# Streaming encoder step: cache, index-key and bias loads moved to the GpSimd DMA queue, key and value stores put on the agenda, and the band mask fill moved

A Trainium2 kernel in Tile, reviewed for correctness before it was run.

## The reference

~~~python
import jax, jax.numpy as jnp
from jax import lax
import numpy as np
D_MODEL = 1024
BATCH = 1
SEQ = 256
DEPTH = 2
DEC_BATCH = 1
DEC_SEQ = 64
PAST_LEN = 256
CHUNK = 64
HEAD_DIM = 64
A_HEADS = D_MODEL // (2 * HEAD_DIM)
B_HEADS = D_MODEL // (2 * HEAD_DIM)
A_WIDTH = A_HEADS * HEAD_DIM
B_WIDTH = B_HEADS * HEAD_DIM
MIX_WIDTH = A_WIDTH + B_WIDTH
A_PAST_CHUNKS = 8
A_PAST = A_PAST_CHUNKS * CHUNK
A_BAND = A_PAST + CHUNK
REL_CLIP = 128
N_REL = 2 * REL_CLIP + 1
IDX_HEADS = 8
IDX_DIM = 64
TOPK_MAX = 256
Q_BLOCK = CHUNK
ROPE_THETA = 10000.0
D_FF = 4 * D_MODEL
LN_EPS = 1e-5
DN_ALPHA = (2 * DEPTH) ** 0.25
DN_BETA = (8 * DEPTH) ** -0.25
IN_SIZES = (A_WIDTH, A_WIDTH, A_WIDTH, B_WIDTH, B_WIDTH, B_WIDTH, IDX_HEADS * IDX_DIM, IDX_DIM, IDX_HEADS)
IN_WIDTH = 3 * A_WIDTH + 3 * B_WIDTH + IDX_HEADS * IDX_DIM + IDX_DIM + IDX_HEADS
kernel_name = 'hybrid_chunkband_dsa_streaming_encoder_step'
def layer_norm(x, g, b):
    xf = x.astype(jnp.float32)
    mu = jnp.mean(xf, -1, keepdims=True)
    var = jnp.mean(jnp.square(xf - mu), -1, keepdims=True)
    y = (xf - mu) * lax.rsqrt(var + LN_EPS)
    return (y * g.astype(jnp.float32) + b.astype(jnp.float32)).astype(x.dtype)
def rope(x, pos):
    half = x.shape[-1] // 2
    inv = ROPE_THETA ** (-jnp.arange(half, dtype=jnp.float32) / half)
    ang = pos.astype(jnp.float32)[:, None] * inv[None, :]
    shp = (pos.shape[0],) + (1,) * (x.ndim - 3) + (half,)
    cos = jnp.cos(ang).reshape(shp)
    sin = jnp.sin(ang).reshape(shp)
    xf = x.astype(jnp.float32)
    x1, x2 = xf[..., :half], xf[..., half:]
    return jnp.concatenate([x1 * cos - x2 * sin, x2 * cos + x1 * sin], -1).astype(x.dtype)
def project(x, w_in, pos):
    bsz, t = x.shape[0], x.shape[1]
    h = jnp.einsum('btd,de->bte', x, w_in)
    cuts = np.cumsum(IN_SIZES)[:-1].tolist()
    qa, ka, va, qb, kb, vb, qi, ki, wi = jnp.split(h, cuts, axis=-1)
    qa = qa.reshape(bsz, t, A_HEADS, HEAD_DIM)
    ka = ka.reshape(bsz, t, A_HEADS, HEAD_DIM)
    va = va.reshape(bsz, t, A_HEADS, HEAD_DIM)
    qb = rope(qb.reshape(bsz, t, B_HEADS, HEAD_DIM), pos)
    kb = rope(kb.reshape(bsz, t, B_HEADS, HEAD_DIM), pos)
    vb = vb.reshape(bsz, t, B_HEADS, HEAD_DIM)
    qi = rope(qi.reshape(bsz, t, IDX_HEADS, IDX_DIM), pos)
    ki = rope(ki, pos)
    wi = wi * (IDX_HEADS * IDX_DIM) ** -0.5
    return qa, ka, va, qb, kb, vb, qi, ki, wi
def band_bias(table, n_q, n_past):
    dist = jnp.arange(n_q)[:, None] + n_past - jnp.arange(n_past + n_q)[None, :]
    idx = jnp.clip(dist, -REL_CLIP, REL_CLIP) + REL_CLIP
    return table[:, idx].astype(jnp.float32)
def band_attention_prompt(q, k, v, table):
    bsz, s_len, nh, hd = q.shape
    nc = s_len // CHUNK
    pad = jnp.zeros((bsz, A_PAST, nh, hd), k.dtype)
    kp = jnp.concatenate([pad, k], 1)
    vp = jnp.concatenate([pad, v], 1)
    bias = band_bias(table, CHUNK, A_PAST)
    qc = q.reshape(bsz, nc, CHUNK, nh, hd).transpose(1, 0, 2, 3, 4)
    scale = hd ** -0.5
    def one_chunk(args):
        c, qblk = args
        start = c * CHUNK
        kb = lax.dynamic_slice_in_dim(kp, start, A_BAND, axis=1)
        vb = lax.dynamic_slice_in_dim(vp, start, A_BAND, axis=1)
        s = jnp.einsum('bqhd,bkhd->bhqk', qblk, kb, preferred_element_type=jnp.float32) * scale + bias
        kpos = start - A_PAST + jnp.arange(A_BAND)
        s = jnp.where(kpos[None, None, None, :] >= 0, s, -jnp.inf)
        p = jax.nn.softmax(s, axis=-1).astype(vb.dtype)
        return jnp.einsum('bhqk,bkhd->bqhd', p, vb)
    o = lax.map(one_chunk, (jnp.arange(nc), qc))
    return o.transpose(1, 0, 2, 3, 4).reshape(bsz, s_len, nh * hd)
def band_attention_step(q, k_new, v_new, k_cache, v_cache, table):
    bsz, t, nh, hd = q.shape
    p_len = k_cache.shape[1]
    kk = jnp.concatenate([k_cache, k_new], 1)
    vv = jnp.concatenate([v_cache, v_new], 1)
    bias = band_bias(table, t, p_len)
    s = jnp.einsum('bqhd,bkhd->bhqk', q, kk, preferred_element_type=jnp.float32) * hd ** -0.5 + bias
    p = jax.nn.softmax(s, axis=-1).astype(vv.dtype)
    return jnp.einsum('bhqk,bkhd->bqhd', p, vv).reshape(bsz, t, nh * hd)
def sparse_attend(q, k, v, qi, w, ki, q_pos, k_pos, topk):
    adm = (k_pos[None, :] // CHUNK) <= (q_pos[:, None] // CHUNK)
    dots = jnp.einsum('qhd,ld->qhl', qi, ki, preferred_element_type=jnp.float32)
    score = jnp.einsum('qh,qhl->ql', w.astype(jnp.float32), jax.nn.relu(dots))
    score = jnp.where(adm, score, -jnp.inf)
    _, idx = lax.top_k(score, topk)
    valid = jnp.take_along_axis(adm, idx, axis=1)
    kg = k[idx]
    vg = v[idx]
    s = jnp.einsum('qhd,qkhd->qhk', q, kg, preferred_element_type=jnp.float32) * q.shape[-1] ** -0.5
    s = jnp.where(valid[:, None, :], s, -jnp.inf)
    p = jax.nn.softmax(s, axis=-1).astype(vg.dtype)
    return jnp.einsum('qhk,qkhd->qhd', p, vg)
def sparse_attention_prompt(q, k, v, qi, w, ki, pos, topk):
    bsz, s_len, nh, hd = q.shape
    nb = s_len // Q_BLOCK
    pos_blk = pos.reshape(nb, Q_BLOCK)
    def per_seq(args):
        qs, ks, vs, qis, ws, kis = args
        def per_block(a):
            bq, bqi, bw, bpos = a
            return sparse_attend(bq, ks, vs, bqi, bw, kis, bpos, pos, topk)
        o = lax.map(per_block, (qs.reshape(nb, Q_BLOCK, nh, hd),
                                qis.reshape(nb, Q_BLOCK, IDX_HEADS, IDX_DIM),
                                ws.reshape(nb, Q_BLOCK, IDX_HEADS), pos_blk))
        return o.reshape(s_len, nh * hd)
    return lax.map(per_seq, (q, k, v, qi, w, ki))
def sparse_attention_step(q, k_new, v_new, qi, w, ki_new, k_cache, v_cache, ki_cache, topk):
    bsz, t, nh, hd = q.shape
    p_len = k_cache.shape[1]
    kk = jnp.concatenate([k_cache, k_new], 1)
    vv = jnp.concatenate([v_cache, v_new], 1)
    kki = jnp.concatenate([ki_cache, ki_new], 1)
    q_pos = p_len + jnp.arange(t)
    k_pos = jnp.arange(p_len + t)
    def per_seq(args):
        qs, ks, vs, qis, ws, kis = args
        return sparse_attend(qs, ks, vs, qis, ws, kis, q_pos, k_pos, topk)
    o = lax.map(per_seq, (q, kk, vv, qi, w, kki))
    return o.reshape(bsz, t, nh * hd)
def post_sublayers(x, oa, ob, w_out, ln1_g, ln1_b, w_up, w_down, ln2_g, ln2_b):
    mix = jnp.einsum('bte,ed->btd', jnp.concatenate([oa, ob], -1), w_out)
    x = layer_norm(DN_ALPHA * x + mix, ln1_g, ln1_b)
    hid = jnp.square(jax.nn.relu(jnp.einsum('btd,df->btf', x, w_up)))
    ff = jnp.einsum('btf,fd->btd', hid, w_down)
    return layer_norm(DN_ALPHA * x + ff, ln2_g, ln2_b)
def setup_inputs(seed: int = 0) -> dict:
    key = jax.random.key(seed)
    ks = jax.random.split(key, 20)
    f32 = jnp.float32
    a_keep = min(A_PAST, PAST_LEN)
    x_prompt = jax.random.normal(ks[0], (BATCH, SEQ, D_MODEL), f32)
    x_sample = jax.random.normal(ks[1], (DEC_BATCH, DEC_SEQ, D_MODEL), f32)
    cache_a_k = jax.random.normal(ks[2], (DEPTH, DEC_BATCH, a_keep, A_HEADS, HEAD_DIM), f32)
    cache_a_v = jax.random.normal(ks[3], (DEPTH, DEC_BATCH, a_keep, A_HEADS, HEAD_DIM), f32) * DN_BETA
    cache_b_k = jax.random.normal(ks[4], (DEPTH, DEC_BATCH, PAST_LEN, B_HEADS, HEAD_DIM), f32)
    cache_b_v = jax.random.normal(ks[5], (DEPTH, DEC_BATCH, PAST_LEN, B_HEADS, HEAD_DIM), f32) * DN_BETA
    cache_b_kidx = jax.random.normal(ks[6], (DEPTH, DEC_BATCH, PAST_LEN, IDX_DIM), f32)
    v_a0 = 2 * A_WIDTH
    v_b0 = 3 * A_WIDTH + 2 * B_WIDTH
    col_scale = jnp.ones((IN_WIDTH,), f32).at[v_a0:v_a0 + A_WIDTH].set(DN_BETA).at[v_b0:v_b0 + B_WIDTH].set(DN_BETA)
    w_in = jax.random.normal(ks[7], (DEPTH, D_MODEL, IN_WIDTH), f32) * D_MODEL ** -0.5 * col_scale
    rel_bias = jax.random.normal(ks[8], (DEPTH, A_HEADS, N_REL), f32) * 0.5
    w_out = jax.random.normal(ks[9], (DEPTH, MIX_WIDTH, D_MODEL), f32) * MIX_WIDTH ** -0.5 * DN_BETA
    ln1_g = 1.0 + 0.05 * jax.random.normal(ks[10], (DEPTH, D_MODEL), f32)
    ln1_b = 0.02 * jax.random.normal(ks[11], (DEPTH, D_MODEL), f32)
    w_up = jax.random.normal(ks[12], (DEPTH, D_MODEL, D_FF), f32) * D_MODEL ** -0.5 * DN_BETA
    w_down = jax.random.normal(ks[13], (DEPTH, D_FF, D_MODEL), f32) * D_FF ** -0.5 * DN_BETA
    ln2_g = 1.0 + 0.05 * jax.random.normal(ks[14], (DEPTH, D_MODEL), f32)
    ln2_b = 0.02 * jax.random.normal(ks[15], (DEPTH, D_MODEL), f32)
    return {'x_prompt': x_prompt, 'x_sample': x_sample,
            'cache_a_k': cache_a_k, 'cache_a_v': cache_a_v,
            'cache_b_k': cache_b_k, 'cache_b_v': cache_b_v, 'cache_b_kidx': cache_b_kidx,
            'w_in': w_in, 'rel_bias': rel_bias, 'w_out': w_out,
            'ln1_g': ln1_g, 'ln1_b': ln1_b, 'w_up': w_up, 'w_down': w_down,
            'ln2_g': ln2_g, 'ln2_b': ln2_b}
def reference(x_prompt, x_sample, cache_a_k, cache_a_v, cache_b_k, cache_b_v, cache_b_kidx,
              w_in, rel_bias, w_out, ln1_g, ln1_b, w_up, w_down, ln2_g, ln2_b):
    s_len = x_prompt.shape[1]
    t_len = x_sample.shape[1]
    p_len = cache_b_k.shape[2]
    pos_p = jnp.arange(s_len)
    pos_s = p_len + jnp.arange(t_len)
    topk_p = min(TOPK_MAX, s_len // 4)
    topk_s = min(TOPK_MAX, (p_len + t_len) // 4)
    keep_a = min(A_PAST, s_len)
    xp, xs = x_prompt, x_sample
    ak_p, av_p, bk_p, bv_p, bi_p = [], [], [], [], []
    ak_s, av_s, bk_s, bv_s, bi_s = [], [], [], [], []
    for l in range(DEPTH):
        qa, ka, va, qb, kb, vb, qi, ki, wi = project(xp, w_in[l], pos_p)
        oa = band_attention_prompt(qa, ka, va, rel_bias[l])
        ob = sparse_attention_prompt(qb, kb, vb, qi, wi, ki, pos_p, topk_p)
        xp = post_sublayers(xp, oa, ob, w_out[l], ln1_g[l], ln1_b[l], w_up[l], w_down[l], ln2_g[l], ln2_b[l])
        ak_p.append(ka[:, s_len - keep_a:])
        av_p.append(va[:, s_len - keep_a:])
        bk_p.append(kb)
        bv_p.append(vb)
        bi_p.append(ki)
        qa, ka, va, qb, kb, vb, qi, ki, wi = project(xs, w_in[l], pos_s)
        oa = band_attention_step(qa, ka, va, cache_a_k[l], cache_a_v[l], rel_bias[l])
        ob = sparse_attention_step(qb, kb, vb, qi, wi, ki, cache_b_k[l], cache_b_v[l], cache_b_kidx[l], topk_s)
        xs = post_sublayers(xs, oa, ob, w_out[l], ln1_g[l], ln1_b[l], w_up[l], w_down[l], ln2_g[l], ln2_b[l])
        ak_s.append(ka)
        av_s.append(va)
        bk_s.append(kb)
        bv_s.append(vb)
        bi_s.append(ki)
    return (xp, xs,
            jnp.stack(ak_p), jnp.stack(av_p), jnp.stack(bk_p), jnp.stack(bv_p), jnp.stack(bi_p),
            jnp.stack(ak_s), jnp.stack(av_s), jnp.stack(bk_s), jnp.stack(bv_s), jnp.stack(bi_s))
_drawn_inputs = setup_inputs
def setup_inputs(seed=0):
    import zlib
    import numpy as np
    out = dict(_drawn_inputs(seed))
    spreads = {}
    factors = {'cache_a_k': 4.623, 'cache_a_v': 3.633, 'rel_bias': 4.458}
    for name, (base, spread) in spreads.items():
        noise = np.random.default_rng([zlib.crc32(name.encode()), seed]).standard_normal(out[name].shape)
        drawn = base * np.exp(spread * noise) if base else spread * noise
        out[name] = __import__('jax').numpy.asarray(drawn.astype(out[name].dtype))
    for name, factor in factors.items():
        out[name] = (out[name] * factor).astype(out[name].dtype)
    return out
~~~

## The kernel before

This version passed the check below.

~~~python
from contextlib import ExitStack
from functools import partial
import numpy as np
import concourse.bass as bass
import concourse.tile as tile
from concourse import mybir
from concourse._compat import with_exitstack
from concourse.masks import make_identity
F32 = mybir.dt.float32
F32R = mybir.dt.float32r
AF = mybir.ActivationFunctionType
ALU = mybir.AluOpType
P = 128
DEPTH = 2
D = 1024
KD = D // P
TP = 256
TS = 64
T = TP + TS
TX = T + 2
HD = 64
NPAIR = 4
NKEY = 320
PAST = 256
DFF = 4096
NF = DFF // P
ALPHA = (2 * DEPTH) ** 0.25
EPS = 1e-5
WI_SCALE = float(np.float32((8 * 64) ** -0.5))
NEG = -1.0e30
TAKEN = -3.0e38
BARRED = -1.0e38
N_UNIT = 67
N_FIRST = 3
FIRST_W = 72 + 2 * P
N_DIST = 447
AHEAD = 4
N_DEFER = 7
N_OUTER = 2
N_SIDE = 4
N_WARM = 6
N_TAIL = 4
TOKENS = slice(0, P), slice(P, 2 * P), slice(T - P, T)
WAIT = [{"lo": 3.4, "rope": 4.6, "scores": 3.4, "peaks": 0.0, "exps": 1.0, "normalise": 5.6, "turn": 3.0,
         "output": 2.0, "finish": 4.0, "value": 5.2, "keys": 6.0, "dots": 10.8, "clip": 0.0, "weigh": 0.2,
         "pick": 4.0, "a": 5.8, "measure": 6.6, "hidden": 4.4, "na": 3, "nb": 1, "pa": 0, "pb": 1, "turn_a": 8.2,
         "apply": 2.6, "renew": 6.2, "renew2": 1.2},
        {"lo": 3.4, "rope": 6.6, "scores": 5.6, "peaks": 0.0, "exps": 2.6, "normalise": 4.2, "turn": 25.8,
         "output": 3.8, "finish": 3.2, "value": 9.2, "keys": 3.0, "dots": 2.8, "clip": 0.0, "weigh": 2.8,
         "pick": 2.2, "a": 0.0, "measure": 3.2, "hidden": 4.0, "na": 2, "nb": 0, "pa": 0, "pb": 0, "turn_a": 5.0,
         "apply": 2.2, "renew": 8.6, "renew2": 1.2}]
IN_NAMES = ["ki0 qi0 qi3 qi2 qi1 qa0 qa1 va2 ka0 va1 ka1 va3 va0 ka3 qa3 ka2 qa2 qb0 kb0 qb3 kb3 qb1 kb1 kb2 qb2 "
            "vb2 vb3 vb1 vb0",
            "va1 va3 va2 va0 qa1 ka1 ka0 qa0 ki0 qi2 qi1 qi0 kb3 qi3 kb1 qa2 ka2 ka3 qa3 kb0 qb2 kb2 qb1 qb0 qb3 "
            "vb1 vb2 vb3 vb0"]
W_IN_ORDER = [[(n[:2], int(n[2])) for n in names.split()] for names in IN_NAMES]
W_IN_AT = {"qa": 0, "ka": 512, "va": 1024, "qb": 1536, "kb": 2048, "vb": 2560, "qi": 3072}
KI_AT = 3584
N_IN = len(W_IN_ORDER[0])
LAYER_UNITS = N_IN + 8 + 32 + 32
OUT_K_ORDER = list(range(8))
NEXT = 3 * 0.136
HALVES = [(h, slice(64 * h, 64 * h + 64)) for h in range(2)]
@with_exitstack
def encoder_step(ctx: ExitStack, tc: tile.TileContext, a: dict):
    nc = tc.nc
    ctx.enter_context(tc.manual_schedule())
    const = ctx.enter_context(tc.tile_pool(name="const", bufs=1))
    sb = ctx.enter_context(tc.tile_pool(name="sb", bufs=1))
    ps = ctx.enter_context(tc.tile_pool(name="ps", bufs=1, space=bass.MemoryType.PSUM))
    def ct(shape, name, dt=F32):
        return const.tile(shape, dt, name=name, tag=name)
    uid = [0]
    def st(shape, tag, bufs, dt=F32):
        uid[0] += 1
        return sb.tile(shape, dt, name=f"{tag}_{uid[0]}", tag=tag, bufs=bufs)
    def acc(tag, bufs):
        uid[0] += 1
        return ps.tile([P, 512], F32, name=f"{tag}_{uid[0]}", tag=tag, bufs=bufs)
    def main_acc():
        return acc("mm", 8 - N_SIDE)
    held = [0]
    def side_banks(n, fn, *args):
        if held[0] + n > N_SIDE:
            later(NEXT, fn, *args)
            return None
        held[0] += n
        return [acc("at", N_SIDE) for _ in range(n)]
    def release(n):
        held[0] -= n
    def unit(dt=F32, w=T):
        return st([P, 3 * P], "u", N_UNIT, dt)[:, :w]
    def temp(tag, bufs):
        return st([P, T], tag, bufs)
    clock = [0.0]
    agenda = []
    def later(dt, fn, *args):
        agenda.append((clock[0] + dt, len(agenda), fn, args))
    def advance(dt):
        clock[0] += dt
        while agenda:
            i = min(range(len(agenda)), key=lambda i: agenda[i][0])
            if agenda[i][0] > clock[0]:
                break
            _, _, fn, args = agenda.pop(i)
            fn(*args)
    def flush():
        while agenda:
            advance(NEXT)
    units = []
    for i in range(DEPTH):
        at_ki = W_IN_ORDER[i].index(("ki", 0))
        units += [(i, None if s == at_ki else s - (s > at_ki)) for s in range(LAYER_UNITS)]
    raw = {}
    split = {}
    at = {"raw": 0, "split": 0}
    def load_raw(i):
        l, c = units[i]
        if c is None:
            t = st([P, 2, KD, P], "raw", 2)
            nc.sync.dma_start(t[:, 0, :, :72], a["w_ki"][l])
            raw[i] = t[:, 0, :, :72]
        elif c % 2 == 0:
            t = st([P, 2, KD, P], "raw", 2)
            if i == N_FIRST:
                for n in range(2):
                    nc.sync.dma_start(t[:, n], a["w_all"][l, c // 2, :, n])
            else:
                nc.sync.dma_start(t, a["w_all"][l, c // 2])
            raw[i] = t[:, 0]
            raw[i + 1] = t[:, 1]
    def need_raw(upto):
        while at["raw"] <= min(upto, len(units) - 1):
            load_raw(at["raw"])
            at["raw"] += 1
    def prefetch(upto):
        while at["split"] <= min(upto, len(units) - 1):
            i = at["split"]
            while i not in raw:
                advance(NEXT)
            w = raw.pop(i)
            n = w.shape[2]
            hi = st([P, KD, P], "wh", 5, F32R)[:, :, :n]
            lo = st([P, KD, P], "wl", 5, F32R)[:, :, :n]
            nc.scalar.activation(hi, w, AF.Copy)
            split[i] = (hi, lo)
            at["split"] += 1
            later(WAIT[l]["lo"], split_rest, i, hi, lo, w)
    def split_rest(i, hi, lo, w):
        nc.vector.tensor_tensor(lo, w, hi.bitcast(F32), op=ALU.subtract)
        whole.add(i)
        if units[i][1] is None or units[i][1] % 2:
            need_raw(i + 3)
    def until(ready):
        while not ready():
            advance(NEXT)
    def mm3(out, i, k, xh, xl, first, last):
        until(lambda: i in whole)
        hi, lo = split[i]
        nc.tensor.matmul(out, hi[:, k], xh, start=first, stop=False)
        nc.tensor.matmul(out, hi[:, k], xl, start=False, stop=False)
        nc.tensor.matmul(out, lo[:, k], xh, start=False, stop=last)
        advance(NEXT)
    x = ct([P, KD, T], "x")
    ident = ct([P, P], "ident")
    mean_w = ct([P, P], "mean_w")
    eps = ct([P, 1], "eps")
    rope = ct([P, 4, T], "rope")
    ln = ct([P, DEPTH, 4, KD], "ln")
    nc.gpsimd.memset(mean_w, -1.0 / D)
    xs = [(unit(F32R), unit(F32R)) for _ in range(KD)]
    fw = [unit(w=FIRST_W) for _ in range(KD)]
    fh, fl = st([P, KD, FIRST_W], "rh", 1, F32R), st([P, KD, FIRST_W], "rl", 1, F32R)
    for i, (c0, c1) in enumerate(((0, 72), (72, 72 + P), (72 + P, FIRST_W))):
        split[i] = fh[:, :, c0:c1], fl[:, :, c0:c1]
    at["raw"], at["split"] = N_FIRST, N_FIRST
    whole = set(range(N_FIRST))
    cuts = [slice(0, 1), slice(1, 2)] + [slice(k, k + 2) for k in range(2, KD, 2)]
    for k in range(2):
        nc.scalar.dma_start(fw[k], a["w_first"][:, k])
    for g in cuts:
        nc.sync.dma_start(x[:, g], a["xT"][:, g])
        for k in range(max(g.start, 2), g.stop):
            nc.sync.dma_start(fw[k], a["w_first"][:, k])
    need_raw(3)
    nc.sync.dma_start(rope, a["rope"])
    need_raw(5)
    nc.sync.dma_start(ln, a["ln"])
    make_identity(nc, ident)
    nc.gpsimd.memset(eps, EPS)
    warm = main_acc()
    for _ in range(N_WARM):
        nc.tensor.matmul(warm[:, :P], mean_w, mean_w, start=True, stop=True)
    for k in range(KD):
        nc.scalar.activation(xs[k][0], x[:, k], AF.Copy)
        if k == 0:
            nc.vector.tensor_copy(fh[:, k], fw[k])
        else:
            nc.scalar.activation(fh[:, k], fw[k], AF.Copy)
        nc.vector.tensor_tensor(xs[k][1], x[:, k], xs[k][0].bitcast(F32), op=ALU.subtract)
        nc.vector.tensor_tensor(fl[:, k], fw[k], fh[:, k].bitcast(F32), op=ALU.subtract)
    fresh = set(range(KD))
    rh, rl = [st([P, KD, FIRST_W], t, 1, F32R)[:, :, :TX] for t in ("rh", "rl")]
    stats = []
    def project(i, defer, *uses):
        prefetch(i + len(uses) - 1 + AHEAD)
        accs = []
        for n in range(len(uses)):
            accs.append(main_acc()[:split[i + n][0].shape[2]])
        for k in range(KD):
            until(lambda: k in (norm.ready if defer else fresh))
            if i == 0:
                for part, of in ((0, 0), (0, 1), (1, 0)):
                    for n, p in enumerate(accs):
                        nc.tensor.matmul(p[:, :T], split[n][part][:, k], xs[k][of], start=k == 0 and part + of == 0,
                                         stop=k == KD - 1 and part == 1)
                advance(N_FIRST * NEXT)
                continue
            for n, p in enumerate(accs):
                if defer:
                    mm3(p[:, :TX], i + n, k, rh[:, k], rl[:, k], k == 0, k == KD - 1)
                else:
                    mm3(p[:, :T], i + n, k, *xs[k], k == 0, k == KD - 1)
        def settle(p, use):
            if not stats:
                later(NEXT, settle, p, use)
                return
            n = p.shape[0]
            mu, rstd = stats
            c, u = st([P, 1], "c", 6)[:n], temp("z", 3)[:n]
            nc.vector.scalar_tensor_tensor(u, mu[:n], p[:, T:T + 1], p[:, :T], op0=ALU.mult, op1=ALU.add)
            nc.vector.tensor_copy(c, p[:, T + 1:TX])
            nc.vector.tensor_tensor(u, u, rstd[:n], op=ALU.mult)
            later(NEXT, use, (u, c))
        for p, use in zip(accs, uses):
            if defer:
                settle(p, use)
            else:
                use((p[:, :T], None))
    def evacuate(dst, src, scale=1.0):
        s, b = src
        if b is None:
            nc.scalar.activation(dst, s, AF.Copy, scale=scale)
        elif scale != 1.0:
            nc.vector.tensor_scalar(dst, s, b, scale, op0=ALU.add, op1=ALU.mult)
        else:
            nc.scalar.activation(dst, s, AF.Identity, bias=b, scale=scale)
    def swap(dst, src):
        for q in range(4):
            nc.scalar.activation(dst[32 * q:32 * q + 32], src[32 * (q ^ 1):32 * (q ^ 1) + 32], AF.Copy)
    def rotate(t, f, sw, c):
        nc.vector.tensor_tensor(t, f, rope[:, c], op=ALU.mult)
        nc.vector.tensor_tensor(sw, sw, rope[:, c + 1], op=ALU.mult)
        nc.vector.tensor_tensor(t, t, sw, op=ALU.add)
    def roped(t, src, c, out, then):
        f, sw = unit(), unit()
        evacuate(f, src)
        swap(sw, f)
        def turn():
            rotate(t, f, sw, c)
            if out is not None:
                nc.sync.dma_start(out, t)
            then()
        later(WAIT[l]["rope"], turn)
    def value(v, src, out, then):
        f = unit()
        evacuate(f, src)
        nc.sync.dma_start(out, f)
        def turn():
            got = side_banks(1, turn)
            if not got:
                return
            pt = got[0]
            release(1)
            for c, n in ((0, P), (1, P), (2, TS)):
                nc.tensor.transpose(pt[:n, c * P:(c + 1) * P], f[:, c * P:c * P + n], ident)
            nc.scalar.activation(v[:, 0:2], pt[:, 0:2 * P].rearrange("p (c d) -> p c d", c=2), AF.Copy)
            nc.scalar.activation(v[:TS, 2], pt[:TS, 2 * P:3 * P], AF.Copy)
            then()
        later(WAIT[l]["value"], turn)
    def bias_tiles(l, j):
        e = a["rel"]
        bp, bs = [unit(w=3 * P) for _ in range(2)], unit()
        for h in range(2):
            off = e.offset + (l * 8 + 2 * j + h) * N_DIST
            for dst, at0, n, m in ((bp[h][:, 0:P], 192, P, P), (bp[h][:, P:], 64, P, 2 * P),
                                   (bs[64 * h:64 * h + 64], 0, TS, NKEY)):
                nc.sync.dma_start(dst, bass.AP(tensor=e.tensor, offset=off + at0, ap=[[1, n], [1, m]]))
            nc.gpsimd.memset(bp[h][64:P, 64:P], NEG)
            nc.gpsimd.memset(bp[h][64:P, 5 * 64:6 * 64], NEG)
        return bp, bs
    def sample_blocks(f, at, keep):
        other = f[:, (at + 64 if keep == 0 else at - 64):][:, :64]
        here = f[:, at:at + 64]
        mine, rest = HALVES[keep][1], HALVES[1 - keep][1]
        nc.gpsimd.tensor_copy(other[rest], here[rest])
        nc.gpsimd.memset(here[rest], 0.0)
        nc.gpsimd.memset(other[mine], 0.0)
    class Pair:
        def __init__(self, l, br, j, add):
            self.qf, self.k, self.v = unit(w=3 * P), unit(), unit(w=3 * P).rearrange("p (c d) -> p c d", c=3)
            self.o = unit(F32R), unit(F32R)
            self.flip = br == "a"
            self.q = self.qf[:, 64:] if self.flip else self.qf[:, :T]
            self.qs = self.qf[:, :P] if self.flip else self.qf[:, 2 * P:]
            nc.gpsimd.memset(self.v[TS:, 2], 0.0)
            self.add = add
            self.kc, self.vc = unit(w=PAST), unit(w=PAST).rearrange("p (c d) -> p c d", c=2)
            nc.sync.dma_start(self.kc, a["kc" + br][l, j])
            nc.sync.dma_start(self.vc, a["vc" + br][l, j])
            self.cols = (slice(192, T), slice(64, 192), slice(0, 64)) if self.flip else (
                slice(0, P), slice(P, 2 * P), slice(TP, T))
            self.have = set()
            self.done = False
        def got(self, what):
            self.have.add(what)
            if what == "q":
                sample_blocks(self.qf, 64 if self.flip else 2 * P, 1 if self.flip else 0)
            if what in "qk" and {"q", "k"} <= self.have:
                later(WAIT[l]["scores"], self.scores)
            if {"v", "p"} <= self.have:
                later(WAIT[l]["output"], self.output)
        def scores(self):
            if not self.add:
                later(NEXT, self.scores)
                return
            q, k = self.q, self.k
            t0, t1, ts = self.cols
            banks = side_banks(3, self.scores)
            if not banks:
                return
            for t, c0, c1 in ((t0, 0, P), (t1, P, 3 * P)):
                for h, r in HALVES:
                    nc.tensor.matmul(banks[h][:, c0:c1], q[r, t], k[r, 0:c1 - c0], start=True, stop=True)
            for keys, c0, c1 in ((self.kc, 0, PAST), (k[:, TP:T], PAST, NKEY)):
                nc.tensor.matmul(banks[2][:, c0:c1], self.qs, keys, start=True, stop=True)
            later(WAIT[l]["peaks"], self.peaks, banks)
        def peaks(self, banks):
            add_p, add_s = self.add
            self.sp = [unit(w=3 * P) for _ in range(2)]
            self.ss = unit()
            self.mx, self.sums = st([P, 5], "mx", 3), st([P, 5], "sums", 3)
            self.parts = []
            for h in range(2):
                for c0, c1 in ((0, P), (P, 3 * P)):
                    self.parts.append((self.sp[h][:, c0:c1], banks[h][:, c0:c1], add_p[h][:, c0:c1]))
            self.parts.append((self.ss, banks[2][:, :NKEY], add_s))
            for i, (dst, s, add) in enumerate(self.parts):
                nc.vector.tensor_tensor_reduce(dst, s, add, scale=1.0, scalar=-3.0e38, op0=ALU.add, op1=ALU.max,
                                               accum_out=self.mx[:, i:i + 1])
            release(3)
            nc.vector.tensor_scalar(self.mx, self.mx, -1.0, None, op0=ALU.mult)
            later(WAIT[l]["exps"], self.exps)
        def exps(self):
            for i, (p, _, _) in enumerate(self.parts):
                nc.scalar.activation(p, p, AF.Exp, bias=self.mx[:, i:i + 1], scale=1.0,
                                     accum_out=self.sums[:, i:i + 1])
            later(WAIT[l]["normalise"], self.normalise)
        def normalise(self):
            nc.vector.reciprocal(self.sums, self.sums)
            for i, (p, _, _) in enumerate(self.parts):
                if i < WAIT[l]["na" if self.flip else "nb"]:
                    nc.scalar.activation(p, p, AF.Copy, scale=self.sums[:, i:i + 1])
                else:
                    nc.vector.tensor_scalar(p, p, self.sums[:, i:i + 1], None, op0=ALU.mult)
            later(WAIT[l]["turn_a" if self.flip else "turn"], self.turn)
        def turn(self):
            banks = side_banks(3, self.turn)
            if not banks:
                return
            release(3)
            self.pt = []
            for h, (p, t) in enumerate(zip((*self.sp, self.ss), banks)):
                pt = unit(w=3 * P)
                if h == 2:
                    nc.gpsimd.memset(pt[TS:, 2 * P:], 0.0)
                for c, n in ((0, P), (1, P), (2, P if h < 2 else TS)):
                    nc.tensor.transpose(t[:n, c * P:(c + 1) * P], p[:, c * P:c * P + n], ident)
                if h < WAIT[l]["pa" if self.flip else "pb"]:
                    nc.vector.tensor_copy(pt, t[:, :3 * P])
                elif h < 2:
                    nc.scalar.activation(pt, t[:, :3 * P], AF.Copy)
                else:
                    nc.scalar.activation(pt[:, :2 * P], t[:, :2 * P], AF.Copy)
                    nc.scalar.activation(pt[:TS, 2 * P:], t[:TS, 2 * P:3 * P], AF.Copy)
                self.pt.append(pt)
            self.got("p")
        def output(self):
            t0, t1, ts = self.cols
            got = side_banks(1, self.output)
            if not got:
                return
            v, vc, pt, p = self.v, self.vc, self.pt, got[0]
            for t, c, n, first, last in ((t0, 0, 0, True, True), (t1, 0, 1, True, False), (t1, 1, 2, False, True)):
                for h, r in HALVES:
                    nc.tensor.matmul(p[r, t], v[:, c, r], pt[h][:, n * P:(n + 1) * P], start=first, stop=last)
            for c, vals in enumerate((vc[:, 0], vc[:, 1], v[:, 2])):
                for h, r in HALVES:
                    nc.tensor.matmul(p[r, ts], vals[:, r], pt[2][:, c * P + 64 * h:c * P + 64 * h + 64],
                                     start=c == 0, stop=c == 2)
            later(WAIT[l]["finish"], self.finish, p)
        def finish(self, p):
            pv = p[:, T - 1::-1] if self.flip else p[:, :T]
            nc.scalar.activation(self.o[0], pv, AF.Copy)
            nc.vector.tensor_tensor(self.o[1], pv, self.o[0].bitcast(F32), op=ALU.subtract)
            release(1)
            self.done = True
    class Index:
        def __init__(self, l):
            self.l = l
            self.qf = [unit(w=3 * P) for _ in range(4)]
            self.q = [q[:, :T] for q in self.qf]
            self.kx = unit(w=PAST)
            nc.sync.dma_start(self.kx, a["kidx"][l])
            self.mask = []
            self.k = self.w = None
            self.weighed = 0
        def keys(self, src):
            self.kw, self.kd, self.sw = unit(), unit(), unit()
            evacuate(self.kw[:72], src)
            for h in range(2):
                nc.scalar.activation(self.kd[64 * h:64 * h + 64], self.kw[0:64], AF.Copy)
            swap(self.sw, self.kd)
            later(WAIT[l]["keys"], self.turn)
        def turn(self):
            self.k = unit()
            rotate(self.k, self.kd, self.sw, 0)
            nc.sync.dma_start(a["o_ki"][self.l], self.k[0:64])
            self.weights()
        def weights(self):
            got = side_banks(1, self.weights)
            if not got:
                return
            release(1)
            kw, pw = self.kw, got[0]
            i8 = ident[64:72, 64:72]
            for c in range(2):
                nc.tensor.matmul(pw[:, 8 * c:8 * c + 8], kw[64:72, c * P:(c + 1) * P], i8, start=True, stop=True)
            for h, r in HALVES:
                nc.tensor.matmul(pw[r, 16:20], kw[64:72, TP:T], i8[:, h::2], start=True, stop=True)
            self.w = st([P, 20], "wi", 1)
            nc.vector.tensor_scalar(self.w, pw[:, 0:20], WI_SCALE, None, op0=ALU.mult)
            self.sp, self.ss = unit(w=3 * P), unit()
            self.cuts = ((self.sp, 0, P), (self.sp, P, 3 * P), (self.ss, 0, NKEY))
        def got(self, j):
            sample_blocks(self.qf[j], 2 * P, 0)
            later(WAIT[l]["dots"], self.dots, j)
        def dots(self, j):
            if self.k is None:
                later(NEXT, self.dots, j)
                return
            q, k = self.q[j], self.k
            banks = side_banks(3, self.dots, j)
            if not banks:
                return
            for c0, c1, t in ((0, P, slice(0, P)), (P, 3 * P, slice(P, 2 * P))):
                for h, r in HALVES:
                    nc.tensor.matmul(banks[h][:, c0:c1], q[r, t], k[r, 0:c1 - c0], start=True, stop=True)
            for keys, c0, c1 in ((self.kx, 0, PAST), (k[:, TP:T], PAST, NKEY)):
                nc.tensor.matmul(banks[2][:, c0:c1], self.qf[j][:, 2 * P:], keys, start=True, stop=True)
            later(WAIT[l]["clip"], self.clip, j, banks)
        def clip(self, j, banks):
            parts = [unit(w=3 * P), unit(w=3 * P), unit()]
            for r, p in zip(parts, banks):
                nc.scalar.activation(r, p[:, :r.shape[1]], AF.Relu)
            release(3)
            later(WAIT[l]["weigh"], self.weigh, j, parts)
        def weigh(self, j, parts):
            if self.w is None:
                later(NEXT, self.weigh, j, parts)
                return
            for h in range(2):
                for i in range(3 if h == 0 else 2):
                    sc, c0, c1 = self.cuts[i]
                    n = 8 * i + (j if i == 2 else 2 * j + h)
                    w, r = self.w[:, n:n + 1], parts[2 if i == 2 else h][:, c0:c1]
                    if self.weighed == 0 and h == 0:
                        nc.vector.tensor_scalar(sc[:, c0:c1], r, w, None, op0=ALU.mult)
                    else:
                        nc.vector.scalar_tensor_tensor(sc[:, c0:c1], r, w, sc[:, c0:c1], op0=ALU.mult, op1=ALU.add)
            self.weighed += 1
            if self.weighed == 4:
                nc.vector.memset(self.sp[0:64, 64:P], BARRED)
                nc.vector.memset(self.sp[0:64, 5 * 64:6 * 64], BARRED)
                other = unit()
                for h, r in HALVES:
                    nc.scalar.activation(other[r], self.ss[64 - 64 * h:128 - 64 * h], AF.Copy)
                later(NEXT, self.fold, other)
        def fold(self, other):
            nc.vector.tensor_tensor(self.ss, self.ss, other, op=ALU.add)
            self.pick(0)
        def pick(self, n):
            now = [c for c, rounds in zip(self.cuts, (8, 8, 10)) if n < rounds]
            tops = [st([P, 8], "m8", 4) for _ in now]
            for m8, (sc, c0, c1) in zip(tops, now):
                nc.vector.max(m8, sc[:, c0:c1])
            for m8, (sc, c0, c1) in zip(tops, now):
                nc.vector.match_replace(out=sc[:, c0:c1], in_to_replace=m8, in_values=sc[:, c0:c1], imm_value=TAKEN)
            if n < 9:
                later(WAIT[l]["pick"], self.pick, n + 1)
                return
            for sc in (self.sp, self.ss):
                nc.vector.tensor_scalar(sc, sc, -2.0e38, NEG, op0=ALU.is_gt, op1=ALU.mult)
            self.mask += [(self.sp, self.sp), self.ss]
    class Norm:
        def __init__(self, l, which, ahead):
            self.g, self.b = ln[:, l, 2 * which], ln[:, l, 2 * which + 1]
            self.ahead = ahead
            self.s1, self.s2 = temp("s1", 1), temp("s2", 1)
            self.left = KD
            self.ready = set()
            self.done = set()
            if ahead:
                gb = ln[:, l, 2 * which:2 * which + 2].rearrange("p a k -> p k a")
                nc.scalar.activation(rh[:, :, T:TX], gb, AF.Copy)
                nc.vector.tensor_tensor(rl[:, :, T:TX], gb, rh[:, :, T:TX].bitcast(F32), op=ALU.subtract)
        def add(self, m, psum):
            r = x[:, m]
            nc.vector.scalar_tensor_tensor(r, r, ALPHA, psum, op0=ALU.mult, op1=ALU.add)
            if self.ahead:
                nc.scalar.activation(rh[:, m, :T], r, AF.Copy, scale=self.g[:, m:m + 1])
            sq = self.s2 if self.left == KD and m == 0 else temp("sq", 2)
            nc.scalar.activation(sq, r, AF.Square)
            later(NEXT, self.sum, m, sq)
        def sum(self, m, sq):
            r = x[:, m]
            if self.ahead:
                nc.vector.scalar_tensor_tensor(rl[:, m, :T], r, self.g[:, m:m + 1], rh[:, m, :T].bitcast(F32),
                                               op0=ALU.mult, op1=ALU.subtract)
            self.ready.add(m)
            if self.left == KD:
                nc.vector.tensor_copy(self.s1, r)
            else:
                nc.vector.tensor_tensor(self.s1, self.s1, r, op=ALU.add)
                nc.vector.tensor_tensor(self.s2, self.s2, sq, op=ALU.add)
            self.left -= 1
            if self.ahead and not self.left:
                later(WAIT[l]["measure"], self.measure)
        def measure(self):
            got = side_banks(2, self.measure)
            if not got:
                return
            release(2)
            pm, pe = got
            nc.tensor.matmul(pm[:, :T], mean_w, self.s1, start=True, stop=True)
            nc.tensor.matmul(pe[:, :T], mean_w, self.s2, start=True, stop=True)
            self.mu, self.rstd = temp("mu", 1), temp("rstd", 1)
            nc.scalar.activation(self.rstd, pm[:, :T], AF.Square)
            nc.scalar.activation(self.mu, pm[:, :T], AF.Copy)
            nc.vector.tensor_tensor(self.rstd, pe[:, :T], self.rstd, op=ALU.add)
            nc.scalar.activation(self.rstd, self.rstd, AF.Sqrt, bias=eps, scale=-1.0)
            nc.vector.reciprocal(self.rstd, self.rstd)
            stats[:] = [self.mu, self.rstd]
        def apply(self, k, to=None):
            r = x[:, k:k + 2]
            for s, op in ((self.mu, ALU.add), (self.rstd, ALU.mult)):
                nc.vector.tensor_tensor(r, r, s[:, None].to_broadcast([P, 2, T]), op=op)
            later(WAIT[l]["apply"], self.scale, k, to)
        def scale(self, k0, to):
            for k in (k0, k0 + 1):
                g, b = self.g[:, k:k + 1], self.b[:, k:k + 1]
                nc.scalar.activation(x[:, k], x[:, k], AF.Identity, bias=b, scale=g)
                self.done.add(k)
            if to is not None:
                for k in (k0, k0 + 1):
                    nc.scalar.activation(to[k][0], x[:, k], AF.Copy)
                later(WAIT[l]["apply"], self.rest, k0, to)
        def rest(self, k0, to):
            for k in (k0, k0 + 1):
                nc.vector.tensor_tensor(to[k][1], x[:, k], to[k][0].bitcast(F32), op=ALU.subtract)
                fresh.add(k)
    class LastNorm(Norm):
        def __init__(self, l, which):
            super().__init__(l, which, False)
            self.rg = st([P, KD, FIRST_W], "rh", 1)[:, :, :T]
            self.g_row = st([P, KD, FIRST_W], "rl", 1)[0:1, 0:4].rearrange("p k t -> p (k t)")[:, :D]
            nc.sync.dma_start(self.g_row, a["g_last"])
            self.ones = unit(w=P)
            nc.gpsimd.memset(self.ones, 1.0)
        def add(self, m, psum):
            if m < KD - 1:
                super().add(m, psum)
            else:
                self.finish(psum)
        def sum(self, m, sq):
            super().sum(m, sq)
            nc.scalar.activation(self.rg[:, m], x[:, m], AF.Copy, scale=self.g[:, m:m + 1])
        def finish(self, psum):
            m, g, b, rg = KD - 1, self.g, self.b, self.rg
            r, sq = x[:, m], temp("sq", 2)
            on_pe = range(N_TAIL)
            pc, pm, pr = side_banks(3, None)
            banks = {}
            def centre(k, part):
                if part == 0:
                    banks[k] = main_acc()[:, :T]
                    nc.tensor.matmul(banks[k], ident, rg[:, k], start=True, stop=False)
                else:
                    nc.tensor.matmul(banks[k], self.g_row[:, k * P:(k + 1) * P], mu, start=False, stop=True)
            def gather(c0, part, first=False, last=False):
                for i, t in enumerate(TOKENS):
                    nc.tensor.matmul(pc[:, c0 + i:c0 + i + 1], part[:, t], mean_w[:, 0:1], start=first and i == 0,
                                     stop=last and i == 2)
            gather(3, self.s2, first=True)
            centre(0, 0)
            nc.vector.scalar_tensor_tensor(r, r, ALPHA, psum, op0=ALU.mult, op1=ALU.add)
            nc.scalar.activation(sq, r, AF.Square)
            nc.vector.tensor_tensor(self.s1, self.s1, r, op=ALU.add)
            gather(0, self.s1)
            gather(3, sq, last=True)
            nc.tensor.matmul(pm[:, :T], mean_w, self.s1, start=True, stop=True)
            mu, w, v = temp("mu", 1)[0:1], st([P, 3], "mx", 3), st([P, 3], "sums", 3)
            nc.scalar.activation(w, pc[:, 0:3], AF.Square)
            nc.scalar.activation(rg[:, m], r, AF.Copy, scale=g[:, m:m + 1])
            nc.vector.tensor_tensor(v, pc[:, 3:6], w, op=ALU.add)
            nc.scalar.activation(v, v, AF.Sqrt, bias=eps, scale=-1.0)
            nc.scalar.activation(mu, pm[0:1, :T], AF.Copy)
            off_pe = [k for k in range(KD) if k not in on_pe]
            def take_mean(k):
                nc.vector.scalar_tensor_tensor(rg[:, k], pm[:, :T], g[:, k:k + 1], rg[:, k], op0=ALU.mult, op1=ALU.add)
            nc.vector.reciprocal(v, v)
            d = temp("rstd", 1)
            nc.vector.tensor_tensor(d[:, :2 * P].rearrange("p (c d) -> p c d", c=2),
                                    ident[:, None].to_broadcast([P, 2, P]),
                                    v[:, 0:2, None].to_broadcast([P, 2, P]), op=ALU.mult)
            nc.scalar.activation(d[:, 2 * P:T], ident[:, 64:P], AF.Copy, scale=v[:, 2:3])
            for k in off_pe:
                take_mean(k)
            centre(1, 0)
            nc.tensor.matmul(pr[:, :T], self.ones, d, start=True, stop=True)
            centre(0, 1)
            centre(1, 1)
            for k in on_pe[2:]:
                centre(k, 0)
                centre(k, 1)
            rstd = temp("sq", 2)
            nc.scalar.activation(rstd, pr[:, :T], AF.Copy)
            for k in off_pe + list(on_pe):
                pair = (banks[k], rstd) if k in banks else (rg[:, k], pr[:, :T])
                nc.vector.tensor_tensor(x[:, k], *pair, op=ALU.mult)
                nc.scalar.activation(x[:, k], x[:, k], AF.Identity, bias=b[:, k:k + 1])
                nc.sync.dma_start(a["o_y"][:, k], x[:, k])
            release(3)
    norm = None
    for l in range(DEPTH):
        base = l * LAYER_UNITS
        index = Index(l)
        pairs = {}
        def take(name, j, src):
            if name == "ki":
                index.keys(src)
            elif name == "qi":
                roped(index.q[j], src, 0, None, lambda: index.got(j))
            else:
                p, kind, br = pairs[name[1], j], name[0], name[1]
                if kind == "v":
                    value(p.v, src, a["o_" + name][l, j], lambda: p.got("v"))
                elif br == "b":
                    roped(getattr(p, kind), src, 2 if kind == "q" else 0, a["o_kb"][l, j] if kind == "k" else None,
                          lambda: p.got(kind))
                elif kind == "q":
                    evacuate(p.q, (src[0][:, T - 1::-1], src[1]), scale=HD ** -0.5)
                    later(WAIT[l]["a"] - WAIT[l]["scores"] if kind == "k" else 0, p.got, kind)
                else:
                    evacuate(p.k, src)
                    nc.sync.dma_start(a["o_ka"][l, j], p.k)
                    later(WAIT[l]["a"] - WAIT[l]["scores"] if kind == "k" else 0, p.got, kind)
        uses = []
        for s, (name, j) in enumerate(W_IN_ORDER[l]):
            br = name[1]
            if name[1] in "ab" and (br, j) not in pairs:
                pairs[br, j] = Pair(l, br, j, bias_tiles(l, j) if br == "a" else index.mask)
            uses.append(partial(take, name, j))
            if l > 0 or s > N_FIRST - 2:
                project(base + s + 1 - len(uses), l > 0 and s < N_DEFER, *uses)
                uses = []
        wo = base + N_IN
        stats.clear()
        norm = Norm(l, 0, True)
        prefetch(wo + AHEAD)
        accs = [main_acc() for _ in range(N_OUTER)]
        order = [pairs["ab"[k // 4], k % 4] for k in OUT_K_ORDER]
        for i, k in enumerate(OUT_K_ORDER):
            until(lambda: order[i].done)
            for m in range(N_OUTER):
                mm3(accs[m][:, :T], wo + m, k, *order[i].o, i == 0, i == KD - 1)
        for m in range(KD):
            if m < N_OUTER:
                p = accs[m]
            else:
                prefetch(wo + m + AHEAD)
                p = main_acc()
                for i, k in enumerate(OUT_K_ORDER):
                    mm3(p[:, :T], wo + m, k, *order[i].o, i == 0, i == KD - 1)
            norm.add(m, p[:, :T])
        hid = {}
        def hidden(f, src):
            u, b = src
            hh, hl = unit(F32R), unit(F32R)
            nc.scalar.activation(u, u, AF.Relu, bias=b)
            nc.scalar.activation(hh, u, AF.Square)
            later(WAIT[l]["hidden"], hidden_rest, f, u, hh, hl)
        def hidden_rest(f, u, hh, hl):
            h = temp("h", 2)
            nc.vector.tensor_tensor(h, u, u, op=ALU.mult)
            nc.vector.tensor_tensor(hl, h, hh.bitcast(F32), op=ALU.subtract)
            hid[f] = hh, hl
        project(wo + KD, True, partial(hidden, 0), partial(hidden, 1))
        for f in range(2, NF):
            project(wo + KD + f, True, partial(hidden, f))
        wd = wo + KD + NF
        final = l == DEPTH - 1
        before = norm
        for m in range(KD):
            if m % 2 == 0:
                later(2.0, before.apply, m)
            p = main_acc()
            for c in range(4):
                prefetch(wd + 4 * m + c + AHEAD)
                for k in range(KD):
                    until(lambda: KD * c + k in hid)
                    mm3(p[:, :T], wd + 4 * m + c, k, *hid[KD * c + k], c + k == 0, c == 3 and k == KD - 1)
            if m == 0:
                norm = LastNorm(l, 1) if final else Norm(l, 1, True)
                stats.clear()
            until(lambda: m in before.done)
            norm.add(m, p[:, :T])
        if not final:
            fresh.clear()
            xs = [(unit(F32R), unit(F32R)) for _ in range(KD)]
            def renew(k, norm=norm, to=xs):
                if stats:
                    norm.apply(k, to)
                else:
                    later(NEXT, renew, k)
            for k in range(0, KD, 2):
                later(WAIT[l]["renew"] + WAIT[l]["renew2"] * k, renew, k)
    flush()
def rope_tables():
    half = HD // 2
    inv = np.float32(10000.0) ** (-np.arange(half, dtype=np.float32) / np.float32(half))
    ang = np.arange(T, dtype=np.float32)[None, :] * inv.astype(np.float32)[:, None]
    c, s = np.cos(ang).astype(np.float32), np.sin(ang).astype(np.float32)
    cos = np.concatenate([c, c, c, c], 0)
    sin = np.concatenate([-s, s, -s, s], 0)
    scale = np.float32(HD ** -0.5)
    return np.ascontiguousarray(np.stack([cos, sin, cos * scale, sin * scale], 1))
def lay_out(i):
    c = np.ascontiguousarray
    xt = np.concatenate([i["x_prompt"][0], i["x_sample"][0]], 0)
    out = {"xT": c(xt.T.reshape(KD, P, T).transpose(1, 0, 2)), "rope": rope_tables()}
    w = i["w_in"].reshape(DEPTH, KD, P, -1)
    out["w_ki"] = c(w[:, :, :, KI_AT:KI_AT + 72].transpose(0, 2, 1, 3))
    def blocks(w, starts):
        b = np.stack([w[:, :, :, s:s + P] for s in starts], 1)
        return b.transpose(0, 1, 3, 2, 4)
    starts = [[W_IN_AT[n] + P * j for n, j in order if n != "ki"] for order in W_IN_ORDER]
    parts = [np.concatenate([blocks(w[l:l + 1], starts[l]) for l in range(DEPTH)])]
    parts.append(blocks(i["w_out"].reshape(DEPTH, KD, P, D), range(0, D, P)))
    parts.append(blocks(i["w_up"].reshape(DEPTH, KD, P, DFF), range(0, DFF, P)))
    wd = i["w_down"].reshape(DEPTH, 4, KD, P, KD, P).transpose(0, 4, 1, 3, 2, 5)
    parts.append(wd.reshape(DEPTH, 32, P, KD, P))
    wa = np.concatenate(parts, 1)
    out["w_all"] = c(wa.reshape(DEPTH, 50, 2, P, KD, P).transpose(0, 1, 3, 2, 4, 5))
    out["w_first"] = c(np.concatenate([out["w_ki"][0], out["w_all"][0, 0, :, 0], out["w_all"][0, 0, :, 1]], 2))
    for br in "ab":
        k = i[f"cache_{br}_k"][:, 0]
        out["kc" + br] = c(k.reshape(DEPTH, PAST, NPAIR, P).transpose(0, 2, 3, 1))
        v = i[f"cache_{br}_v"][:, 0]
        out["vc" + br] = c(v.reshape(DEPTH, 2, P, NPAIR, P).transpose(0, 3, 2, 1, 4))
    ki = i["cache_b_kidx"][:, 0].transpose(0, 2, 1)
    out["kidx"] = c(np.concatenate([ki, ki], 1))
    r = i["rel_bias"]
    out["rel"] = c(np.concatenate([np.repeat(r[:, :, 256:], N_DIST - 256, 2), r[:, :, :0:-1]], 2))
    lns = np.stack([i["ln1_g"], i["ln1_b"], i["ln2_g"], i["ln2_b"]], 1)
    out["g_last"] = c(i["ln2_g"][DEPTH - 1:])
    out["ln"] = c(lns.reshape(DEPTH, 4, KD, P).transpose(3, 0, 1, 2))
    return out
_OUTS = {
    "o_y": (P, KD, T),
    "o_ka": (DEPTH, NPAIR, P, T), "o_va": (DEPTH, NPAIR, P, T),
    "o_kb": (DEPTH, NPAIR, P, T), "o_vb": (DEPTH, NPAIR, P, T),
    "o_ki": (DEPTH, HD, T),
}
def kernel(**inputs):
    import concourse.bacc as bacc
    from concourse.bass_utils import run_bass_kernel_spmd
    arrays = lay_out({k: np.asarray(v) for k, v in inputs.items()})
    nc = bacc.Bacc("TRN2", target_bir_lowering=False, num_devices=1)
    aps = {}
    for name, v in arrays.items():
        aps[name] = nc.dram_tensor(name, v.shape, mybir.dt.from_np(v.dtype), kind="ExternalInput").ap()
    for name, shape in _OUTS.items():
        aps[name] = nc.dram_tensor(name, shape, F32, kind="ExternalOutput").ap()
    with tile.TileContext(nc) as tc:
        encoder_step(tc, aps)
    r = run_bass_kernel_spmd(nc, [arrays], core_ids=[0]).results[0]
    c = np.ascontiguousarray
    y = np.asarray(r["o_y"]).transpose(1, 0, 2).reshape(D, T).T
    out = [c(y[None, :TP]), c(y[None, TP:])]
    heads = {}
    for n in ("ka", "va", "kb", "vb"):
        heads[n] = np.asarray(r["o_" + n]).reshape(DEPTH, 8, HD, T).transpose(0, 3, 1, 2)[:, None]
    heads["ki"] = np.asarray(r["o_ki"]).transpose(0, 2, 1)[:, None]
    order = ("ka", "va", "kb", "vb", "ki")
    return tuple(out + [c(heads[n][:, :, :TP]) for n in order] + [c(heads[n][:, :, TP:]) for n in order])
~~~

## The change

The change takes traffic off the SP queue so that weight loads are not held up behind other transfers. Bias tiles, K/V caches and cached index keys are now loaded with `nc.gpsimd.dma_start`, and key and value stores go through `put`, which traces each store `STORE` = 10 µs of model time after its data exists. The `NEG` fills of the bias tiles move from `bias_tiles` to `Pair.scores`, so GpSimd does not wait for a bias load right after issuing it.

~~~diff
--- before.py
+++ after.py
@@ -39,8 +39,9 @@
 N_OUTER = 2
 N_SIDE = 4
 N_WARM = 6
 N_TAIL = 4
+STORE = 10.0
 TOKENS = slice(0, P), slice(P, 2 * P), slice(T - P, T)
 WAIT = [{"lo": 3.4, "rope": 4.6, "scores": 3.4, "peaks": 0.0, "exps": 1.0, "normalise": 5.6, "turn": 3.0,
          "output": 2.0, "finish": 4.0, "value": 5.2, "keys": 6.0, "dots": 10.8, "clip": 0.0, "weigh": 0.2,
          "pick": 4.0, "a": 5.8, "measure": 6.6, "hidden": 4.4, "na": 3, "nb": 1, "pa": 0, "pb": 1, "turn_a": 8.2,
@@ -103,8 +104,10 @@
             if agenda[i][0] > clock[0]:
                 break
             _, _, fn, args = agenda.pop(i)
             fn(*args)
+    def put(out, t):
+        later(STORE, nc.sync.dma_start, out, t)
     def flush():
         while agenda:
             advance(NEXT)
     units = []
@@ -258,15 +261,15 @@
         swap(sw, f)
         def turn():
             rotate(t, f, sw, c)
             if out is not None:
-                nc.sync.dma_start(out, t)
+                put(out, t)
             then()
         later(WAIT[l]["rope"], turn)
     def value(v, src, out, then):
         f = unit()
         evacuate(f, src)
-        nc.sync.dma_start(out, f)
+        put(out, f)
         def turn():
             got = side_banks(1, turn)
             if not got:
                 return
@@ -284,11 +287,9 @@
         for h in range(2):
             off = e.offset + (l * 8 + 2 * j + h) * N_DIST
             for dst, at0, n, m in ((bp[h][:, 0:P], 192, P, P), (bp[h][:, P:], 64, P, 2 * P),
                                    (bs[64 * h:64 * h + 64], 0, TS, NKEY)):
-                nc.sync.dma_start(dst, bass.AP(tensor=e.tensor, offset=off + at0, ap=[[1, n], [1, m]]))
-            nc.gpsimd.memset(bp[h][64:P, 64:P], NEG)
-            nc.gpsimd.memset(bp[h][64:P, 5 * 64:6 * 64], NEG)
+                nc.gpsimd.dma_start(dst, bass.AP(tensor=e.tensor, offset=off + at0, ap=[[1, n], [1, m]]))
         return bp, bs
     def sample_blocks(f, at, keep):
         other = f[:, (at + 64 if keep == 0 else at - 64):][:, :64]
         here = f[:, at:at + 64]
@@ -305,10 +306,10 @@
             self.qs = self.qf[:, :P] if self.flip else self.qf[:, 2 * P:]
             nc.gpsimd.memset(self.v[TS:, 2], 0.0)
             self.add = add
             self.kc, self.vc = unit(w=PAST), unit(w=PAST).rearrange("p (c d) -> p c d", c=2)
-            nc.sync.dma_start(self.kc, a["kc" + br][l, j])
-            nc.sync.dma_start(self.vc, a["vc" + br][l, j])
+            nc.gpsimd.dma_start(self.kc, a["kc" + br][l, j])
+            nc.gpsimd.dma_start(self.vc, a["vc" + br][l, j])
             self.cols = (slice(192, T), slice(64, 192), slice(0, 64)) if self.flip else (
                 slice(0, P), slice(P, 2 * P), slice(TP, T))
             self.have = set()
             self.done = False
@@ -333,8 +334,12 @@
                 for h, r in HALVES:
                     nc.tensor.matmul(banks[h][:, c0:c1], q[r, t], k[r, 0:c1 - c0], start=True, stop=True)
             for keys, c0, c1 in ((self.kc, 0, PAST), (k[:, TP:T], PAST, NKEY)):
                 nc.tensor.matmul(banks[2][:, c0:c1], self.qs, keys, start=True, stop=True)
+            if self.flip:
+                for b in self.add[0]:
+                    nc.gpsimd.memset(b[64:P, 64:P], NEG)
+                    nc.gpsimd.memset(b[64:P, 5 * 64:6 * 64], NEG)
             later(WAIT[l]["peaks"], self.peaks, banks)
         def peaks(self, banks):
             add_p, add_s = self.add
             self.sp = [unit(w=3 * P) for _ in range(2)]
@@ -410,9 +415,9 @@
             self.l = l
             self.qf = [unit(w=3 * P) for _ in range(4)]
             self.q = [q[:, :T] for q in self.qf]
             self.kx = unit(w=PAST)
-            nc.sync.dma_start(self.kx, a["kidx"][l])
+            nc.gpsimd.dma_start(self.kx, a["kidx"][l])
             self.mask = []
             self.k = self.w = None
             self.weighed = 0
         def keys(self, src):
@@ -424,9 +429,9 @@
             later(WAIT[l]["keys"], self.turn)
         def turn(self):
             self.k = unit()
             rotate(self.k, self.kd, self.sw, 0)
-            nc.sync.dma_start(a["o_ki"][self.l], self.k[0:64])
+            put(a["o_ki"][self.l], self.k[0:64])
             self.weights()
         def weights(self):
             got = side_banks(1, self.weights)
             if not got:
@@ -662,9 +667,9 @@
                     evacuate(p.q, (src[0][:, T - 1::-1], src[1]), scale=HD ** -0.5)
                     later(WAIT[l]["a"] - WAIT[l]["scores"] if kind == "k" else 0, p.got, kind)
                 else:
                     evacuate(p.k, src)
-                    nc.sync.dma_start(a["o_ka"][l, j], p.k)
+                    put(a["o_ka"][l, j], p.k)
                     later(WAIT[l]["a"] - WAIT[l]["scores"] if kind == "k" else 0, p.got, kind)
         uses = []
         for s, (name, j) in enumerate(W_IN_ORDER[l]):
             br = name[1]
~~~

## The check

The check is the build for the chip, then a run in the instruction-level simulator with its race detector on. The run must end, and the outputs must be finite and agree with the reference within bounds. The ways it can end:

A. it passes
B. a data race: two accesses to the same memory (SBUF, PSUM or DRAM) that nothing orders, a PSUM bank conflict among them
C. a semaphore race: a wait that different increments can meet, or an increment or clear that is not ordered with a wait and can change what the wait sees
D. deadlock or hang: instructions wait on each other for ever, whether the build finds the cycle, the simulator stops, or the run times out
E. NaN or inf turns up in an output or on the way
F. wrong values: finite, but they differ from the reference by more than the check allows
G. a read of memory that was never written or still holds another tile's data, or an access out of bounds
H. the build refuses the kernel: no space, an operand or instruction that the hardware rules do not allow, or a check of the builder such as low-precision accumulation
I. the chip stops the program with an error

## The review, before the run

**Slots of tag "u" (most at risk).** A delayed store keeps its tile alive longer in program order, and there are 67 slots. One `mm3` advances the clock by 0.408 µs and one projected block by 3.26 µs, so 10 µs is about three blocks.

- `value`'s `f` already lives until its transposes, 5.2 µs (layer 0) or 9.2 µs (layer 1) after evacuation. It gains at most 4.8 µs.
- `ka` is read by `scores` about 6 µs after evacuation when its query is ready, so it gains about 4 µs.
- `kb` is stored 10 µs after its rotation, while `scores` follows at least 3.4 µs after it. It gains up to 6.6 µs.
- Index `self.k` gains little or nothing, because `dots` reads it for longer.

Estimated live units in layer 0:

- Near 25 µs: 16 `xs`, about 11 for the index and 20 for three A pairs, so 47. Only the index-key store is pending by then, and `dots` still needs its tile.
- Near 75 µs: about 49, plus one held `kb`.
- Near 90 µs: about 48, plus one or two held tiles.

Layer 1 peaks near 46 µs at about 59. The V stores have left by about 24 µs, and `kb3` and the index key are still needed by compute, so the delay adds nothing there.

The feed-forward phase holds 64 `hid` units plus `self.ones`. It starts after eight output blocks (26 µs), and the last store is traced 10 µs after the last V block, so nothing overlaps. The count stays below 67.

**Queue cycles.** Every slot wait points at earlier traced work, and each engine runs in traced order. A GpSimd load that waits for a slot can delay `sample_blocks` but cannot close a cycle. The same holds for a store behind a `raw` load on SP.

**Data at the delayed store.** `f` in `value`, `p.k`, the rotated `t` and `self.k` are never written again; `sample_blocks` edits only `qf`. `later(STORE, nc.sync.dma_start, out, t)` binds its arguments at the call, so a later change of `l` or `j` does no harm. `advance` picks by time only, so extra entries do not reorder the others. `flush()` drains anything left.

**Bias tiles.** Two loads fill columns 0:128 and 128:384, then the two memsets run, then `tensor_tensor_reduce` in `peaks` reads.
- The memsets are traced before `later(WAIT[l]["peaks"], self.peaks, banks)`, so the reader follows them, and Tile orders load, memset and read by their overlap.
- Retries leave `scores` before the memsets, at `if not banks: return`.
- `self.add[0]` is the `bp` list only when `self.flip`. B pairs hold `index.mask` and skip the block.
- Each A pair owns its bias tiles. The filled ranges are unchanged.

**GpSimd DMA legality.** All moved loads are fp32 to fp32, plain copies from DRAM to SBUF. The Trainium skill's "DMA: Bandwidth & Descriptors" restricts transpose to the other queues, and none is used here. Each row is one contiguous run, with at most 128 rows per load.

**Space.** The pools sum to about 212,608 bytes per partition. The skill's "SBUF — State Buffer" leaves about 208 KiB after the descriptor scratch. The new queue therefore has its ring area, and no tile changed size.

**Uninitialised reads.** `kc`, `vc`, `kx` and the bias tiles are filled in full as before. The tail of `v` is still cleared.

**PSUM.** `release` and bank counts are untouched, and the added memsets touch only SBUF.

**Numerics.** The arithmetic is the same on the same values.

**Least trusted place.** The live-unit count under `put`, because it depends on model time. The margin is about eight units at the layer 1 peak, where no store adds to it.

Chances: A 0.88, B 0.03, C 0.02, D 0.03, E 0.005, F 0.01, G 0.01, H 0.01, I 0.005.

Forecast: A

## The result

The version passed the check. It also gave the right result on a Trainium2 chip.

## Which parts matter

Each of these was run through the same check:

- the change without its part at lines 268 to 290 (from `nc.sync.dma_start(out, f)`) of the kernel before: passed the check
- the change without its part at lines 309 to 310 (from `nc.sync.dma_start(self.kc, a["kc" + br][l, j])`) of the kernel before: passed the check
- the change without its part at lines 337 to 414 (from `later(WAIT[l]["peaks"], self.peaks, banks)`) of the kernel before: gave wrong values ("output 0 (1, 256, 1024): relative error 3.923e-02 (under 2e-2 is asked for); farthest at (0, 14, 736): -0.5491383075714111 for -0.1404748409986496 / output 1 (1, 64, 1024): relative error 8.115e-07 (under 2e-2 is asked for); farthest at (0, 4, 127): 2.9521424770355225 for 2.9521470069885254 / output 2 (2, 1, 256, 8, 64): relative error 1.806e-02 (under 2e-2 is asked for); farthest at (1, 0, 1, 7, 29): 0.23541516065597534 for 0.010508894920349121")

## Why

The run with the part at lines 337 to 414 left out shows what carries the result. The removed lines in `bias_tiles` took both `NEG` fills away, and the new loop in `Pair.scores` is the only place that puts them back. Without it the band mask is missing.

The error sits where that predicts:

- For A pairs the query columns are reversed, and `t0` is `slice(192, T)`, so partitions 64 to 127 of the first block hold prompt positions 63 down to 0.
- The fill `b[64:P, 64:P]` bars chunk 0 from keys 64 to 127. The fill `b[64:P, 5 * 64:6 * 64]` bars positions 128 to 191 from keys 192 to 255.
- The farthest error of output 0 is at position 14, in chunk 0. That of output 2 is at layer 1, position 1, also chunk 0. The layer 1 keys are projected from a stream that layer 0 has already spoiled.
- Output 1 is the sample stream. It uses `bs`, which has no fill, and stays at 8.115e-07.

That part also holds the index-key load. `self.kx` is read only in the sample's `dots` matmul, so the sound output 1 clears it.

**Fill against load and reader.** The loads write columns 0:128 and 128:384. The memsets overlap both and come later in code order, so Tile orders them. `peaks` reads the tile and is put on the agenda by `later(WAIT[l]["peaks"], self.peaks, banks)`, after the memsets. A wait of 0.0 does not reverse this, because `advance` calls the entry only after `scores` has returned. A retry leaves at `if not banks:`, before the fills.

Two slips would have broken it (not run). Fills placed in `peaks` after `tensor_tensor_reduce` would come too late and should give the same missing mask. Without `if self.flip`, the loop would reach `self.add[0]` of a B pair, the index mask `(self.sp, self.sp)`, and bar chunk 1 from its own keys.

**Both fills present.** With lines 268 to 290 left out, the old fills stay in `bias_tiles` beside the new ones and the bias loads stay on SP. That passed, so filling twice does no harm. The same part holds the `put` in `value`, so immediate V stores pass too.

**Cache loads.** With lines 309 to 310 left out, `kc` and `vc` load from SP and the check passes. Either queue is correct. The rows are fp32 on both sides and plainly copied.

**Delayed stores.** `later(STORE, nc.sync.dma_start, out, t)` takes its arguments at the call, and no code writes the V `f`, the A key, the rotated B key or the index key after that. Each store therefore still reads its tile's final contents. What it costs is time in tag "u": the tile keeps one of 67 slots until the store. With too many held, the first write of a new tile would stand earlier in code order than the store that frees its slot. The builder would have to find that. The build passed with `STORE = 10.0`.

**Not settled.** The margin in "u" was estimated, not measured, and no run varies `STORE`. The stores of the A, B and index keys were not left out separately, nor was the index-key load. No time was shown, so whether the change is faster is open.

## On a chip

The chip gave the right result, so correctness there is shown for this input. How long the moved loads take is not: the Trainium skill's "SBUF — State Buffer" says GpSimd-issued DMAs can be held while VectorE runs a 2-port mode, which costs time and not values. `STORE` counts the model's time, as the code of `clock` shows, so it says nothing of the real gap on a chip.

## The review in hindsight

The forecast was right. The deciding step was on the bias tiles: "The memsets are traced before `later(WAIT[l]["peaks"], self.peaks, banks)`, so the reader follows them", together with the checks on the retry path and on `self.flip`. The run without that part confirms that the moved fills carry the mask.

One step is worded too broadly: "Every slot wait points at earlier traced work". That holds only while no more than 67 units are live at once, the newly written one counted. If the delayed stores filled tag "u", the wait would point at a store that comes later in code order. The review's own slot count is what closes this, and that count is an estimate. The review named it as the least trusted place, and the build bears out that it fits, not the margin of about eight.

## What to carry to other kernels

When an initialisation or a mask fill moves from where a tile is made to where it is used, check that the new place runs on every path that reaches the reader, before the reader in code order, and only for the tiles that need it. Treat removal and re-insertion as one change: here one half alone lost the mask and gave wrong values, while doing both fills was harmless. When a store is delayed, check that nothing rewrites its tile and count the slots it holds until then.
